# A change to a kernel

A Trainium2 kernel in raw Bass. Each change is traced through the code before it is run; then its result is given, and at the end why.

## The inputs

From the reference program:

~~~python
D_MODEL = 1024
BATCH = 1
SEQ = 512
DEPTH = 2
HEAD_DIM = 64
BLOCK = 128
A_Q_HEADS = 8
A_KV_HEADS = 2
A_WINDOW = 128
B_Q_HEADS = 8
B_KV_HEADS = 2
CMP_LEN = 32
CMP_STRIDE = 16
CMP_HIDDEN = 128
SLC_LEN = 64
N_SLC = 16
N_LOCAL_SLC = 2
B_WINDOW = 512
D_FF = 2816
CONV_WIDTH = 3
ROPE_THETA = 10000.0
EPS = 1e-6
TINY = 1e-30
A_WIDTH = A_Q_HEADS * HEAD_DIM
A_KV_WIDTH = A_KV_HEADS * HEAD_DIM
B_WIDTH = B_Q_HEADS * HEAD_DIM
B_KV_WIDTH = B_KV_HEADS * HEAD_DIM
N_NSA_GATES = 3 * B_Q_HEADS
IN_SIZES = (A_WIDTH, A_KV_WIDTH, A_KV_WIDTH,
            B_WIDTH, B_KV_WIDTH, B_KV_WIDTH, B_KV_WIDTH, B_KV_WIDTH, B_KV_WIDTH, B_KV_WIDTH,
            N_NSA_GATES, D_MODEL, D_MODEL)
IN_COLS = sum(IN_SIZES)
SSM_HEAD_DIM = 64
SSM_HEADS = D_MODEL // SSM_HEAD_DIM
SSM_WIDTH = SSM_HEADS * SSM_HEAD_DIM
SSM_GROUPS = 2
SSM_STATE = 128
SSM_CONV = 7
SSM_CHUNK = 128
ATTN_HEAD_DIM = 64
ATTN_HEADS = D_MODEL // ATTN_HEAD_DIM
ATTN_KV_HEADS = ATTN_HEADS // 4
WINDOW = 128
def setup_inputs(seed=0):
    out = dict(first_inputs(seed))
    for name, value in second_inputs(seed + 1).items():
        if name != "x":
            out[name + "_2"] = value
    return out
def setup_inputs(seed=0):
    import zlib
    import numpy as np
    out = dict(_drawn_inputs(seed))
    spreads = {}
    factors = {'cmp_b1': 3.645,
     'ffn_conv_b': 4.15,
     'conv_b_2': 8.0,
     'd_skip_2': 2.67,
     'attn_sink_2': 8.0,
     'ffn_conv_b_2': 8.0,
     'rel_bias_2': 2.743}
    for name, (base, spread) in spreads.items():
        noise = np.random.default_rng([zlib.crc32(name.encode()), seed]).standard_normal(out[name].shape)
        drawn = base * np.exp(spread * noise) if base else spread * noise
        out[name] = __import__('jax').numpy.asarray(drawn.astype(out[name].dtype))
    for name, factor in factors.items():
        out[name] = (out[name] * factor).astype(out[name].dtype)
    return out
~~~

## The kernel

This version passes the check below. Parts that the changes do not touch are left out, as marked.

~~~python
from contextlib import ExitStack
import concourse.bass as bass
import numpy as np
from concourse import mybir
F32 = mybir.dt.float32
F32R = mybir.dt.float32r
I32 = mybir.dt.int32
ALU = mybir.AluOpType
ACT = mybir.ActivationFunctionType
AX = mybir.AxisListType
P = 128
S = 512
NB = S // P
D = 1024
DT = D // P
HD = 64
DEPTH = 2
# ... lines 18 to 22 left out
FT = FF // P
KD = FT // 2
N_IN = 33
T_BR = N_IN
T_OUT1 = T_BR + 8
T_OUT2 = N_IN
T_UP = 49
T_DOWN = T_UP + 2 * FT
N_TILES = T_DOWN + 2 * DT
N_SLOTS = N_TILES + 1
N_WIDE = T_DOWN
CREDIT = 2
ROT_CONV = 7
C_ID, C_ROT, C_MEAN, C_ONE, C_CAUS, C_BAND, C_CMP = 0, 128, 256, 384, 512, 1024, 1280
C_TRIF, C_TRIB, C_STRF, C_STRB, C_INVF = 1408, 1536, 1664, 1792, 1920
# ... lines 38 to 42 left out
class Stage:
    def __init__(self, sem, name, known):
        self.sem, self.name, self.known = sem, name, known
        self.count, self.i, self.per, self.layer = 0, 0, 0, 0
    def begin(self, layer):
        self.layer, self.count = layer * self.known.get((self.name, "total"), 1), 0
    def end(self):
        self.known[self.name, "total"] = self.count
    def tick(self):
        self.count += 1
        return self.sem, 1
    def so_far(self):
        return self.sem, self.layer + self.i * self.per + self.count
    def mark(self, key):
        self.known[self.name, key] = (self.count, self.per)
    def each(self, key, first, per, n):
        self.known[self.name, key] = (first, per)
        self.count = max(self.count, first + (n - 1) * per)
    def at(self, layer, key, i=0):
        count, per = self.known.get((self.name, key), (1, 1))
        return self.sem, layer * self.known.get((self.name, "total"), 1) + i * per + count
def rolled(eng, n, body, stages, peel=0):
    starts = [s.count for s in stages]
    for s, start in zip(stages, starts):
        s.per = s.known.get((s.name, "per", start), 1)
    for i in range(peel):
        for s, start in zip(stages, starts):
            s.count = start
            s.i = i
        body(i)
    with eng.Fori(peel, n) as i:
        for s, start in zip(stages, starts):
            s.count, s.i = start, i
        body(i)
    for s, start in zip(stages, starts):
        per = s.count - start
        s.known[s.name, "per", start] = per
# ... lines 80 to 86 stand in the diff
PAR1 = 16 * 5
SSD = [(d, c if d == 0 else NB - 1 - c, g) for d in range(2) for c in range(NB) for g in range(2)]
# ... lines 89 to 92 left out
KEEPS = [x for x, (d, c, g) in enumerate(SSD) if not last_chunk(d, c)]
OFFS = [x for x, (d, c, g) in enumerate(SSD) if not first_chunk(d, c)]
# ... lines 95 to 98 left out
def build(nc, a, known):
    with ExitStack() as ctx:
        sems = {n: ctx.enter_context(nc.semaphore(n)) for n in STAGES}
# ... lines 102 to 108 stand in the diff
                "slot_taken", "scores_seen", "swapped")}
        top = [(nc.sbuf_base + 63) // 64 * 64]
        def fixed(name, shape, dt=F32):
            h = nc.alloc_sbuf_tensor_at(name, shape, dt, offset=top[0])
# ... lines 113 to 119 stand in the diff
        WH = fixed("WH", [P, 2, KD, P], F32R)
        WL = fixed("WL", [P, 2, KD, P], F32R)
        CON = fixed("CON", [P, N_CONST])
# ... lines 123 to 128 left out
        W2C = fixed("W2C", [P, 2, HD])
        DTK = nc.alloc_sbuf_tensor_at("DTK", [P, NB, 32], F32, offset=w2c_at)
# ... lines 131 to 136 stand in the diff
        def reg(name, kb, shape, dt=F32, base=None):
            return nc.alloc_sbuf_tensor_at(name, shape, dt, offset=(region if base is None else base) + int(kb * 1024))
# ... lines 139 to 145 stand in the diff
        K3 = reg("K3", 24, [P, 3, S])
# ... lines 147 to 151 left out
        CB = reg("CB", 76, [P, 2, S])
        CBS = reg("CBS", 80, [P, 2, S])
        PTS1 = reg("PTS1", 84, [P, 2, S])
        STG = reg("STG", 88, [P, 2, S])
# ... lines 156 to 165 left out
        Y1 = reg("Y1", 68, [P, DT, S])
# ... lines 167 to 173 left out
        YF = reg("YF", 88, [P, DT, S])
        XBC = reg("XBC", 0, [P, 12, S])
        Z = reg("Z", 24, [P, DT, S])
        Q2 = reg("Q2", 40, [P, DT, S])
# ... lines 178 to 186 left out
        XT = reg("XT", 56, [P, NB, D])
        BT = reg("BT", 72, [P, NB, 2 * P])
        A2 = reg("A2", 76, [P, 2, 8, P])
        MM = reg("MM", 84, [P, 2, 8, P])
        CE = reg("CE", 92, [P, 2, 8, P])
# ... lines 192 to 199 stand in the diff
        RELB = reg("RELB", 2, [P, 16])
# ... lines 201 to 207 left out
        MEAN = CON[:, C_MEAN:C_MEAN + P]
# ... lines 209 to 212 left out
        TRI = [CON[:, C_TRIF:C_TRIF + P], CON[:, C_TRIB:C_TRIB + P]]
# ... lines 214 to 219 stand in the diff
        def used(ph, l, n):
            return l * N_SLOTS + (ph * DEPTH * N_SLOTS + CREDIT + n + 1)
        def ready(ph, l, n):
            return l * (2 * N_SLOTS) + (ph * DEPTH * N_SLOTS + CREDIT + n + 1) * 2
# ... lines 224 to 427 left out
        NBANK = 2
        def norm_act(act, l, n, tiles, waits, scale=1.0, part=0):
            N = norm[n]
            if not part:
                N["sq"].begin(l)
                N["rs"].begin(l)
            for t, src in enumerate(tiles):
                waits(t)
                if t >= 2:
                    act.wait_ge(*N["pe"].at(l, (part, t - 2)))
                elif part:
                    act.wait_ge(*N["pe"].at(l, (part - 1, len(tiles) - 2 + t)))
                nc.scalar.activation(SQ[:, t % 2, :], src, ACT.Square).then_inc(*N["sq"].tick())
                N["sq"].mark((part, t))
            act.wait_ge(*N["pe"].at(l, (part, len(tiles) - 1)))
            if part:
                act.wait_ge(*N["dve"].at(l, ("ri", part - 1)))
            nc.scalar.activation(RS[:, :], B[NBANK][:, :], ACT.Sqrt, bias=EPSB,
                                 scale=scale).then_inc(*N["rs"].tick())
            N["rs"].mark(part)
# ... lines 448 to 493 stand in the diff
        xt = [X[:, t, :] for t in range(DT)]
        hh = [HH[:, t, :] for t in range(DT)]
        hl = [HL[:, t, :] for t in range(DT)]
# ... lines 497 to 501 left out
                sp.wait_ge(sem["w_split"], ready(ph, l, n - 2))
# ... lines 503 to 517 left out
        def _(pool):
            pool.sem_inc(sem["w_split"], 2 * CREDIT)
            def split(ph, l, n, slot, width, more=0):
                per = [N_SLOTS // 2, N_SLOTS // 2 - 1][slot]
                pool.wait_ge(sem[f"raw{slot}"], l * (16 * per) + loads(ph, per, n, slot))
                pool.wait_ge(sem["tile_used"], used(ph, l, n - 2))
                pool.sem_inc(sem["slot_taken"], 1)
                nc.gpsimd.tensor_scalar(flat(WH, slot)[:, 0:width], RAW[:, slot, 0:width], 1.0, 1.0, ALU.mult,
                                        ALU.mult).then_inc(sem["w_split"], 1)
                pool.wait_ge(sem["w_split"], ready(ph, l, n) - 1)
                nc.gpsimd.tensor_tensor(flat(WL, slot)[:, 0:width], RAW[:, slot, 0:width],
                                        flat(WH, slot)[:, 0:width].bitcast(F32),
                                        ALU.subtract).then_inc(sem["w_split"], 1 + more)
            def loads(ph, per, n, slot):
# ... lines 532 to 549 stand in the diff
            def product(out, slot, wk, xh, xl, ks, start, stop):
                n = len(ks)
                for j, k in enumerate(ks):
                    for p, (w, x) in enumerate(((WH, xh), (WH, xl), (WL, xh))):
                        last = nc.tensor.matmul(out, w[:, slot, wk + j, :], x[:, k, :],
                                                start=start and j == 0 and p == 0, stop=stop and j == n - 1 and p == 2)
                return last
            def tile(ph, l, n, slot, bank, xh, xl, ks=range(8), start=True, stop=True, more=0):
                pe.wait_ge(sem["w_split"], ready(ph, l, n))
                product(B[bank][:, :], slot, 0, xh, xl, list(ks), start, stop).then_inc(sem["tile_used"], 1 + more)
            def quarter(ph, l, part, first, bank, dv, key):
                n, q = first + part // 4, part % 4
                if q == 0:
                    pe.wait_ge(sem["w_split"], ready(ph, l, n))
                    if part >= 8:
                        pe.wait_ge(*dv.at(l, (key, part // 4 - 2)))
# ... lines 566 to 589 stand in the diff
                    for m in range(2):
                        n0 = i * 4 + (T_DOWN + 2 * m)
                        if not first:
                            pe.wait_ge(*st_read.at(l, ("down", m), i - 1))
                        tile(ph, l, n0, T_DOWN % 2, m, GH, GL, range(KD), True, False)
# ... lines 595 to 600 stand in the diff
                body(n - 1, last=True)
# ... lines 602 to 608 left out
            with pe.Fori(0, DEPTH) as l:
                norm_pe(pe, l, "pre1", DT)
                me, ac, dv = st["in1_pe"], st["in1_act"], st["in1_dve"]
# ... lines 612 to 661 left out
                def cmp_turn(i):
# ... lines 663 to 668 left out
                    last.then_inc(*cm.tick())
# ... lines 670 to 680 stand in the diff
                        hidden()
# ... lines 682 to 700 left out
                def branches(i):
                    for j in range(2):
# ... lines 703 to 706 left out
                        pe.wait_ge(sem["w_split"], ready(0, l, n))
                        product(B[2 * j][:, :], slot, 0, HH, HL, [0, 1, 2, 3], True, True)
                        product(B[2 * j + 1][:, :], slot, 4, HH, HL, [4, 5, 6, 7], True, True)\
                            .then_inc(sem["tile_used"], 1)
                rolled(pe, 4, branches, [], peel=1)
                pe.wait_ge(*st["br_dve"].at(l, ("low", 1), 3))
                def out1(i):
                    for j in range(2):
                        n = i * 2 + (T_OUT1 + j)
# ... lines 716 to 727 stand in the diff
                me.begin(l)
                def post2(n):
                    p = POST2.index(n)
                    pe.wait_ge(*ac.at(l, ("copied", n)))
                    if p >= 2:
                        pe.wait_ge(*dv.at(l, ("read", POST2[p - 2])))
# ... lines 734 to 737 left out
# ... lines 738 to 748 stand in the diff
# ... lines 749 to 777 left out
                me, ac, dv = st["ssd_pe"], st["ssd_act"], st["ssd_dve"]
                me.begin(l)
                pe.wait_ge(*st["tok_act"].at(l, 9))
                def decays(x):
# ... lines 782 to 788 stand in the diff
                        last = nc.tensor.matmul(B[h][:, :], STR[d],
                                                A2[:, x % 2, 4 * h:4 * h + 4, :].rearrange("p h l -> p (h l)"),
# ... lines 791 to 814 left out
                for x, (d, c, g) in enumerate(SSD):
                    off, keep = not first_chunk(d, c), not last_chunk(d, c)
# ... lines 817 to 822 stand in the diff
                    if x:
                        pe.wait_ge(*dv.at(l, ("y", x - 1)))
# ... lines 825 to 831 left out
                    if keep:
                        pe.wait_ge(*dv.at(l, ("dsx", x)))
                        if (dx := last_keep(x)) is not None:
                            pe.wait_ge(*dv.at(l, ("state", dx)))
                        nc.tensor.matmul(B[7][:, :], BT[:, c, g * P:(g + 1) * P],
                                         DSX[:, x % 2, :, :].rearrange("p h d -> p (h d)"), start=True,
# ... lines 838 to 857 stand in the diff
        @block.scalar
        def _(act):
# ... lines 860 to 880 left out
                            act.wait_ge(sem["tile_used"], used(ph, l, n))
# ... lines 882 to 905 left out
            with act.Fori(0, DEPTH) as l:
# ... lines 907 to 963 left out
                    act.wait_ge(sem["tile_used"], used(0, l, n))
# ... lines 965 to 992 left out
                        act.wait_ge(sem["tile_used"], used(0, l, 17 + k))
# ... lines 994 to 999 left out
                act.wait_ge(sem["tile_used"], used(0, l, N_IN - 1))
# ... lines 1001 to 1006 left out
                me, dv = st["br_act"], st["br_dve"]
# ... lines 1008 to 1018 left out
                def out1(i):
                    for j in range(2):
# ... lines 1021 to 1032 stand in the diff
                for k in ("sq", "rs", "hi"):
                    norm["fpre1"][k].end()
# ... lines 1035 to 1037 left out
                def down1(i):
                    for m in range(2):
# ... lines 1040 to 1051 stand in the diff
                act.dma_start(ROWS[:, :], a["rows2"][l].partition_broadcast(P)).then_inc(sem["par2"], 16)
# ... lines 1053 to 1060 left out
                me, pe, dv = st["in2_act"], st["in2_pe"], st["in2_dve"]
# ... lines 1062 to 1065 left out
                for n in range(13):
                    act.wait_ge(sem["tile_used"], used(1, l, n))
                    src = B[n % 2][:, :]
# ... lines 1069 to 1098 left out
                        act.wait_ge(sem["tile_used"], used(1, l, i * 2 + (13 + j)))
# ... lines 1100 to 1119 left out
                        act.wait_ge(sem["tile_used"], used(1, l, 25 + k))
# ... lines 1121 to 1129 left out
                for x in range(10):
                    act.wait_ge(*pe.at(l, x))
                    dst = XT[:, :, x * P:(x + 1) * P] if x < 8 else BT[:, :, (x - 8) * P:(x - 7) * P]
                    nc.scalar.activation(dst, B[x % 2][:, :].rearrange("p (b c) -> p b c", b=NB),
# ... lines 1134 to 1139 stand in the diff
                    off, keep = not first_chunk(d, c), not last_chunk(d, c)
                    act.wait_ge(*pe.at(l, ("seg", x)))
# ... lines 1142 to 1153 left out
                    if off:
                        act.wait_ge(*pe.at(l, ("cum", x)))
                        for h in range(2):
                            nc.scalar.activation(CE[:, x % 2, 4 * h:4 * h + 4, :].rearrange("p h l -> p (h l)"),
# ... lines 1158 to 1170 stand in the diff
                             lambda t, part=part: act.wait_ge(*st["ysplit_dve"].at(l, ("z", 4 * part + t))),
                             scale=2.0, part=part)
# ... lines 1173 to 1182 stand in the diff
            norm["last"]["sq"].end()
            norm["last"]["rs"].end()
            act.wait_ge(*norm["last"]["dve"].at(0, "out"))
            act.dma_start(a["out"], X[:, :, :]).then_inc(sem["y_out"], 16)
            act.wait_ge(sem["y_out"], 16)
        @block.vector
        def _(dve):
# ... lines 1190 to 1244 left out
                            dve.wait_ge(sem["tile_used"], used(ph, l, i * 4 + (T_UP + 2 * q + 1)))
# ... lines 1246 to 1367 left out
                        dve.wait_ge(sem["tile_used"], used(0, l, i * 2 + (T_BR + j)))
# ... lines 1369 to 1407 left out
            with dve.Fori(0, DEPTH) as l:
# ... lines 1409 to 1484 left out
                me, pe, ac = st["ssd_dve"], st["ssd_pe"], st["ssd_act"]
                me.begin(l)
# ... lines 1487 to 1517 stand in the diff
                                        DCS[:, x % 2, 0, :].unsqueeze(2).broadcast_to([P, 8, HD]),
                                        ALU.mult).then_inc(*me.tick())
# ... lines 1520 to 1526 stand in the diff
                    if off:
                        dve.wait_ge(*ac.at(l, ("cum", x)))
                        if keep:
                            V.tensor_copy(DCS[:, x % 2, 1, :], CE[:, x % 2, :, end]).then_inc(*me.tick())
# ... lines 1531 to 1535 left out
                def results(x):
# ... lines 1537 to 1551 left out
                    if keep:
# ... lines 1553 to 1560 left out
                            V.tensor_tensor(hst, hst, b7, ALU.add).then_inc(*me.tick())
# ... lines 1562 to 1571 stand in the diff
                results(len(SSD) - 1)
# ... lines 1573 to 1575 left out
                dve.wait_ge(*st["ssd_dve"].so_far())
                dve.wait_ge(*st["z_dve"].so_far())
                for t in range(8):
# ... lines 1579 to 1589 stand in the diff
                    norm_ri(dve, l, "grp2", part)
# ... lines 1591 to 1594 left out
                me = st["out2_dve"]
# ... lines 1596 to 1602 stand in the diff
                rolled(dve, DT // 2, out2, [me])
                me.end()
                dve.wait_ge(*st["out2_dve"].at(l, ("x", 1), DT // 2 - 1))
# ... lines 1606 to 1614 left out
                        dve.wait_ge(sem["tile_used"], used(1, l, i * 4 + (T_DOWN + 2 * m + 1)))
# ... lines 1616 to 1667 left out
def tiles(w, cols):
    k = w.shape[0] // P
    w = w[:, cols] if cols is not None else w
    m = w.shape[1] // P
    return w.reshape(k, P, m, P).transpose(2, 1, 0, 3).reshape(m, P, k * P)
# ... lines 1673 to 1678 left out
def lay_out(x):
# ... lines 1680 to 1688 left out
    at = np.cumsum([0, 512, 128, 128, 512, 128, 128, 128, 128, 128, 128, 24, 1024, 1024])
# ... lines 1690 to 1692 left out
    for l in range(DEPTH):
        w = x["w_in"][l]
        parts = [tiles(w, np.concatenate([ksb, kwb, ka, vsb, vwb, va, kcb, vcb])), tiles(pad_cols(w[:, gate]), None),
                 tiles(w, np.concatenate([qb[pair1], qa[pair1], ga, gb]))]
# ... lines 1697 to 1711 left out
                               zip([0, 1024, 2560, 2592, 3616, 3872], [1024, 2560, 2592, 3616, 3872, 4128]))
# ... lines 1713 to 1719 stand in the diff
                       .reshape(2 * DT, P, KD * P))
# ... lines 1721 to 1729 left out
    ins.update(wide0=np.stack(wide[0]), wide1=np.stack(wide[1]), deep0=np.stack(deep[0]), deep1=np.stack(deep[1]),
               p1=np.stack(p1), p2=np.stack(p2), w1c=np.stack([np.stack(w) for w in w1c]), w2c=np.stack(w2c))
# ... lines 1732 to 1740 left out
        before = dict(known)
# ... lines 1742 to 1752 left out
~~~

## The check

Each version is built for the chip and then run in the instruction-level simulator with its race detector on. The run must end, and the outputs must be finite and agree with the reference within bounds. A version can fail by a data race, a semaphore race, a deadlock, NaN or inf, wrong values, a read of memory that it has not written, or a refusal by the build. The simulator fills memory that was never written with NaN and refuses most reads of bytes that still belong to an earlier tile.

## Change 1, to the kernel above

~~~diff
--- before.py
+++ after.py
@@ -80,7 +80,7 @@
         s.count, s.i, s.per = start + n * per, 0, 0
 STAGES = """in1_act in1_pe in1_dve cmp_dve cmp_pe cmp_act att1_pe att1_act att1_dve gate1_act osplit_act
 osplit_dve br_dve br_act out1_act up1_act up1_dve down1_act post_dve in2_act in2_pe in2_dve conv_act
-conv_dve silu_act z_act z_dve tok_pe tok_act att2_pe att2_act att2_dve ssd_pe ssd_act ssd_dve ysplit_act
+conv_dve silu_act z_act z_dve tok_pe tok_act att2_pe att2_act att2_dve ssd_pe ssd_act ssd_dve ssd_pool ysplit_pool ysplit_act
 ysplit_dve out2_dve up2_act up2_dve down2_dve once_dve once_act once_pe""".split()
 POST = [0, 1, 2, 3, 4, 5] + list(range(8, 17))
 POST2 = [2, 3, 12]
@@ -102,7 +102,7 @@
         st = {n: Stage(s, n, known) for n, s in sems.items()}
         def norm_stages(name):
             return {k: Stage(ctx.enter_context(nc.semaphore(f"{name}_{k}")), f"{name}_{k}", known)
-                    for k in ("sq", "pe", "rs", "dve", "hi")}
+                    for k in ("sq", "pe", "rs", "dve", "hi", "pool")}
         norm = {n: norm_stages(n) for n in ("pre1", "post1", "fpre1", "fpost1", "pre2", "grp2", "fpre2", "last")}
         sem = {n: ctx.enter_context(nc.semaphore(n)) for n in
                ("raw0", "raw1", "w_split", "tile_used", "consts", "x_in", "par1", "par2", "v_out", "v_in", "y_out", "layer_done",
@@ -113,7 +113,6 @@
             top[0] += (int(np.prod(shape[1:])) * 4 + 63) // 64 * 64
             return h
         X = fixed("X", [P, DT, S])
-        hh_at = top[0]
         HH = fixed("HH", [P, DT, S], F32R)
         HL = fixed("HL", [P, DT, S], F32R)
         RAW = fixed("RAW", [P, 2, KD * P])
@@ -131,6 +130,7 @@
         ADT = fixed("ADT", [P, NB, 32])
         ROWS = fixed("ROWS", [P, 48])
         SMALL = fixed("SMALL", [P, 128])
+        CBM = fixed("CBM", [P, P])
         region = top[0]
         usable = nc.sbuf_usable_end - region
         assert usable >= 112 * 1024, usable
@@ -139,7 +139,7 @@
         SQ = reg("SQ", 104, [P, 2, S])
         RS = reg("RS", 108, [P, S])
         RI = reg("RI", 110, [P, S])
-        H32 = reg("H32", 92, [P, 2, S])
+        H32 = reg("H32", 88, [P, 4, S])
         QA = reg("QA", 0, [P, 4, S])
         QR = reg("QR", 8, [P, 4, S])
         QB = reg("QB", 16, [P, 4, S])
@@ -192,8 +192,6 @@
         XDT = reg("XDT", 100, [P, 2, 8, HD])
         DSX = reg("DSX", 104, [P, 2, 8, HD])
         HST = reg("HST", 108, [P, 2, 8, HD])
-        CBM = nc.alloc_sbuf_tensor_at("CBM", [P, 2, P], F32, offset=hh_at + 1024)
-        DCS = nc.alloc_sbuf_tensor_at("DCS", [P, 2, 2, 8], F32, offset=hh_at + 2048)
         YMH = reg("YMH", 56, [P, DT, S], F32R)
         YML = reg("YML", 72, [P, DT, S], F32R)
         ONEHOT = reg("ONEHOT", 0, [P, S])
@@ -214,6 +212,7 @@
         STR = [CON[:, C_STRF:C_STRF + P], CON[:, C_STRB:C_STRB + P]]
         SUMS, MINS, RR, TS, ES = (SMALL[:, 8 * k:8 * k + 8] for k in range(5))
         CMN, CSM = (SMALL[:, 40 + 16 * k:56 + 16 * k] for k in range(2))
+        DCS = SMALL[:, 40:72].rearrange("p (x k h) -> p x k h", x=2, k=2)
         NSNK = SMALL[:, 72:88]
         AROW = SMALL[:, 88:120]
         B = [ctx.enter_context(nc.psum_tensor(f"bank{k}", [P, S], F32)) for k in range(8)]
@@ -448,46 +447,84 @@
         def norm_end(*stages):
             for s in stages:
                 s.end()
-        def norm_pe(pe, l, n, count, parts=1):
+        def norm_pe(pe, l, n, count):
+            norm[n]["pe"].begin(l)
+            norm_sums(pe, l, n, count, 0)
+            norm[n]["pe"].end()
+        def norm_sums(pe, l, n, count, part):
             N = norm[n]
-            N["pe"].begin(l)
-            for part in range(parts):
-                for t in range(count):
-                    pe.wait_ge(*N["sq"].at(l, (part, t)))
-                    if part and t == 0:
-                        pe.wait_ge(*N["rs"].at(l, part - 1))
-                    nc.tensor.matmul(B[NBANK][:, :], MEAN, SQ[:, t % 2, :], start=t == 0,
-                                     stop=t == count - 1).then_inc(*N["pe"].tick())
-                    N["pe"].mark((part, t))
-            N["pe"].end()
+            for t in range(count):
+                pe.wait_ge(*N["sq"].at(l, (part, t)))
+                if part and t == 0:
+                    pe.wait_ge(*N["rs"].at(l, part - 1))
+                nc.tensor.matmul(B[NBANK][:, :], MEAN, SQ[:, t % 2, :], start=t == 0,
+                                 stop=t == count - 1).then_inc(*N["pe"].tick())
+                N["pe"].mark((part, t))
         def norm_ri(dve, l, n, part=0):
             N = norm[n]
             dve.wait_ge(*N["rs"].at(l, part))
             nc.vector.reciprocal(RI[:, :], RS[:, :]).then_inc(*N["dve"].tick())
             N["dve"].mark(("ri", part))
             dve.wait_ge(*N["dve"].so_far())
+        def low(eng, l, n, t, lows, his, part, stage):
+            N = norm[n]
+            eng.wait_ge(*N["hi"].at(l, (part, t)))
+            eng.tensor_tensor(lows[t], H32[:, t % 4, :], his[t].bitcast(F32), ALU.subtract).then_inc(*N[stage].tick())
+            N[stage].mark(("low", part, t))
+        def low_at(l, n, t, part=0):
+            N = norm[n]
+            return N["pool" if t in on_pool(n, part) else "dve"].at(l, ("low", part, t))
+        def on_pool(n, part):
+            return () if (n, part) == ("grp2", 0) else (0, 2) if n == "grp2" else (0, 2, 3, 5, 6)
         def split_dve(dve, l, n, tiles, gains, lows, his, part=0):
             N = norm[n]
-            def low(t):
-                dve.wait_ge(*N["hi"].at(l, (part, t)))
-                nc.vector.tensor_tensor(lows[t], H32[:, t % 2, :], his[t].bitcast(F32),
-                                        ALU.subtract).then_inc(*N["dve"].tick())
-                N["dve"].mark(("low", part, t))
             for t, src in enumerate(tiles):
-                if t >= 2 or part:
-                    dve.wait_ge(*N["dve"].so_far())
-                nc.vector.scalar_tensor_tensor(H32[:, t % 2, :], src, gains[t], RI[:, :], ALU.mult,
+                if t >= 4:
+                    dve.wait_ge(*low_at(l, n, t - 4, part))
+                elif part:
+                    dve.wait_ge(*low_at(l, n, t, part - 1))
+                nc.vector.scalar_tensor_tensor(H32[:, t % 4, :], src, gains[t], RI[:, :], ALU.mult,
                                                ALU.mult).then_inc(*N["dve"].tick())
                 N["dve"].mark(("h32", part, t))
-                if t:
-                    low(t - 1)
-            low(len(tiles) - 1)
+                if t and t - 1 not in on_pool(n, part):
+                    low(nc.vector, l, n, t - 1, lows, his, part, "dve")
+            low(nc.vector, l, n, len(tiles) - 1, lows, his, part, "dve")
+        def split_pool(pool, l, n, lows, his, part=0):
+            for t in on_pool(n, part):
+                low(nc.gpsimd, l, n, t, lows, his, part, "pool")
         def split_act(act, l, n, his, part=0):
             N = norm[n]
             for t, hi in enumerate(his):
                 act.wait_ge(*N["dve"].at(l, ("h32", part, t)))
-                nc.scalar.activation(hi, H32[:, t % 2, :], ACT.Copy).then_inc(*N["hi"].tick())
+                nc.scalar.activation(hi, H32[:, t % 4, :], ACT.Copy).then_inc(*N["hi"].tick())
                 N["hi"].mark((part, t))
+        def along_act(act, l, n, i, j, src):
+            N = norm[n]
+            if not isinstance(i, int):
+                act.wait_ge(*N["pe"].at(l, ("along", j), i - 1))
+            nc.scalar.activation(SQ[:, j, :], src, ACT.Square).then_inc(*N["sq"].tick())
+            N["sq"].mark(("along", j))
+        def along_begin(l, n, which):
+            N = norm[n][which]
+            N.begin(l)
+            if which == "pe":
+                N.each(("along", 0), 1, 2, 4)
+                N.each(("along", 1), 2, 2, 4)
+        def along_pe(pe, l, n, i, j):
+            N = norm[n]
+            if isinstance(i, int) and (i, j) == (0, 0):
+                return
+            pi, pj = (i, 0) if j else (i - 1, 1)
+            pe.wait_ge(*N["sq"].at(l, ("along", pj), pi))
+            nc.tensor.matmul(B[NBANK][:, :], MEAN, SQ[:, pj, :], start=isinstance(i, int) and (i, j) == (0, 1),
+                             stop=isinstance(i, int) and i == 4).then_inc(N["pe"].sem, 1)
+        def along_rs(act, l, n):
+            N = norm[n]
+            N["rs"].begin(l)
+            act.wait_ge(*N["pe"].at(l, ("along", 1), 3))
+            nc.scalar.activation(RS[:, :], B[NBANK][:, :], ACT.Sqrt, bias=EPSB).then_inc(*N["rs"].tick())
+            N["rs"].mark(0)
+            N["rs"].end()
         EPSB = EPS
         gain1 = lambda c: [P1[:, c + t, :] for t in range(DT)]
         gain2 = lambda c: [P2[:, c + t, :] for t in range(DT)]
@@ -532,18 +569,83 @@
                 return (n - slot) * 8 + (ph * DEPTH * per * 16 + 16)
             def flat(w, slot):
                 return w[:, slot, :, :].rearrange("p k m -> p (k m)")
-            for ph in range(2):
-                with pool.Fori(0, DEPTH) as l:
-                    with pool.Fori(0, N_WIDE // 2) as i:
-                        for j in range(2):
-                            split(ph, l, i * 2 + j, j, 8 * P)
-                    n = N_WIDE - 1
-                    split(ph, l, n, n % 2, 8 * P)
-                    split(ph, l, n + 1, (n + 1) % 2, KD * P)
-                    with pool.Fori(0, (2 * DT - 2) // 2) as i:
-                        for j in range(2):
-                            split(ph, l, i * 2 + (T_DOWN + 1 + j), (T_DOWN + 1 + j) % 2, KD * P)
-                    split(ph, l, N_TILES - 1, (N_TILES - 1) % 2, KD * P, more=2)
+            def one(ph, l, n):
+                split(ph, l, n, n % 2, 8 * P)
+            def pairs(ph, l, lo, hi):
+                with pool.Fori(lo // 2, hi // 2) as i:
+                    for j in range(2):
+                        split(ph, l, i * 2 + j, j, 8 * P)
+                if hi % 2:
+                    one(ph, l, hi - 1)
+            def norm_lows(l, n):
+                norm[n]["pool"].begin(l)
+                split_pool(pool, l, n, hl, hh)
+                norm[n]["pool"].end()
+            def ffn(ph, l, N):
+                one(ph, l, T_UP + 1)
+                norm_lows(l, N)
+                one(ph, l, T_UP + 2)
+                pairs(ph, l, T_UP + 3, N_WIDE)
+                n = N_WIDE
+                split(ph, l, n, n % 2, KD * P)
+                with pool.Fori(0, (2 * DT - 2) // 2) as i:
+                    for j in range(2):
+                        split(ph, l, i * 2 + (T_DOWN + 1 + j), (T_DOWN + 1 + j) % 2, KD * P)
+                split(ph, l, N_TILES - 1, (N_TILES - 1) % 2, KD * P, more=2)
+            with pool.Fori(0, DEPTH) as l:
+                one(0, l, 0)
+                one(0, l, 1)
+                norm_lows(l, "pre1")
+                pairs(0, l, 2, T_UP + 1)
+                ffn(0, l, "fpre1")
+            with pool.Fori(0, DEPTH) as l:
+                one(1, l, 0)
+                one(1, l, 1)
+                norm_lows(l, "pre2")
+                pairs(1, l, 2, T_OUT2 + 1)
+                one(1, l, T_OUT2 + 1)
+                me, pe, ys = st["ssd_pool"], st["ssd_pe"], st["ysplit_pool"]
+                me.begin(l)
+                ys.begin(l)
+                pool.wait_ge(*st["tok_act"].at(l, 9))
+                def spread(x):
+                    d, c, g = SSD[x]
+                    if x >= 2:
+                        pool.wait_ge(*pe.at(l, ("cum", x - 2) if x - 2 in OFFS else ("seg", x - 2)))
+                    nc.gpsimd.tensor_tensor(A2[:, x % 2, :, :], TRI[d].unsqueeze(1).broadcast_to([P, 8, P]),
+                                    ADT[:, c, d * 16 + g * 8:d * 16 + g * 8 + 8].unsqueeze(2).broadcast_to([P, 8, P]),
+                                    ALU.mult).then_inc(*me.tick())
+                    me.mark(("a2", x))
+                spread(0)
+                for x, (d, c, g) in enumerate(SSD):
+                    if x + 1 < len(SSD):
+                        spread(x + 1)
+                    if x >= 2:
+                        pool.wait_ge(*pe.at(l, ("y", x - 2)))
+                    if x >= 2 and x - 2 in KEEPS:
+                        pool.wait_ge(*st["ssd_dve"].at(l, ("dsx", x - 2)))
+                    xs = XT[:, c, g * 512:(g + 1) * 512].rearrange("p (h d) -> p h d", d=HD)
+                    nc.gpsimd.tensor_tensor(XDT[:, x % 2, :, :], xs,
+                                    DTK[:, c, d * 16 + g * 8:d * 16 + g * 8 + 8].unsqueeze(2).broadcast_to([P, 8, HD]),
+                                    ALU.mult).then_inc(*me.tick())
+                    me.mark(("xdt", x))
+                    if x < 8:
+                        pool.wait_ge(*st["ysplit_act"].at(l, ("hi", x)))
+                        nc.gpsimd.tensor_tensor(HL[:, x, :], Q2[:, x, :], HH[:, x, :].bitcast(F32),
+                                                ALU.subtract).then_inc(*ys.tick())
+                        ys.mark(("low", x))
+                me.end()
+                ys.end()
+                one(1, l, T_OUT2 + 2)
+                one(1, l, T_OUT2 + 3)
+                N = norm["grp2"]["pool"]
+                N.begin(l)
+                split_pool(pool, l, "grp2", [YML[:, 4 + t, :] for t in range(4)], [YMH[:, 4 + t, :] for t in range(4)],
+                           part=1)
+                N.end()
+                one(1, l, T_OUT2 + 4)
+                pairs(1, l, T_OUT2 + 5, T_UP + 1)
+                ffn(1, l, "fpre2")
         @block.tensor
         def _(pe):
             pe.sem_inc(sem["tile_used"], CREDIT)
@@ -566,24 +668,28 @@
                 last = product(B[bank(n)][:, :], n % 2, 2 * q, HH, HL, [2 * q, 2 * q + 1], q == 0, q == 3)
                 if q == 3:
                     last.then_inc(sem["tile_used"], 1)
-            def first_tile(ph, l, N, xh, xl):
-                pe.wait_ge(sem["w_split"], ready(ph, l, 0 if N.startswith("pre") else T_UP))
+            def first_tiles(ph, l, N):
+                n = 0 if N.startswith("pre") else T_UP
+                pe.wait_ge(sem["w_split"], ready(ph, l, n + 1))
                 for k in range(8):
-                    pe.wait_ge(*norm[N]["dve"].at(l, ("low", 0, k)))
-                    last = product(B[0][:, :], 0 if N.startswith("pre") else T_UP % 2, k, xh, xl, [k], k == 0, k == 7)
-                last.then_inc(sem["tile_used"], 1)
+                    pe.wait_ge(*low_at(l, N, k))
+                    for j in range(2):
+                        last = product(B[j][:, :], (n + j) % 2, k, HH, HL, [k], k == 0, k == 7)
+                        if k == 7:
+                            last.then_inc(sem["tile_used"], 1)
             def up(ph, l, N, ac, dv):
                 def body(i):
                     for j in range(4):
                         n = i * 4 + (T_UP + j)
-                        if isinstance(i, int) and j == 0:
-                            first_tile(ph, l, N, HH, HL)
+                        if isinstance(i, int) and j < 2:
+                            if j == 0:
+                                first_tiles(ph, l, N)
                             continue
                         if not isinstance(i, int):
                             pe.wait_ge(*dv.at(l, ("read", j), i - 1))
                         tile(ph, l, n, (T_UP + j) % 2, j, HH, HL)
                 rolled(pe, FT // 2, body, [], peel=1)
-            def down_all(ph, l, st_g, st_read):
+            def down_all(ph, l, st_g, st_read, along=lambda i, m: None):
                 pe.wait_ge(*st_g.at(l, ("low", 1), FT // 2 - 1))
                 n = DT // 2
                 def body(i, first=False, last=False):
@@ -595,6 +701,7 @@
                         pe.wait_ge(sem["w_split"], ready(ph, l, n0 + 1))
                         product(B[m][:, :], 1 - T_DOWN % 2, 0, GH, GL, list(range(KD, FT)), False, True)\
                             .then_inc(sem["tile_used"], 2 if last and m == 1 else 1)
+                        along(i, m)
                 body(0, first=True)
                 with pe.Fori(1, n - 1) as i:
                     body(i)
@@ -670,11 +777,11 @@
                     cm.mark(("t", i))
                 for n in range(17):
                     if n == 0:
-                        first_tile(0, l, "pre1", HH, HL)
+                        first_tiles(0, l, "pre1")
                         continue
                     if n >= 2:
                         pe.wait_ge(*ac.at(l, ("copied", n - 2)))
-                    tile(0, l, n, n % 2, n % 2, HH, HL)
+                        tile(0, l, n, n % 2, n % 2, HH, HL)
                     if n - 1 in POST:
                         post(n - 1)
                     if n == 11:
@@ -716,12 +823,17 @@
                         if not isinstance(i, int):
                             pe.wait_ge(*st["out1_act"].at(l, ("out", j), i - 1))
                         tile(0, l, n, (T_OUT1 + j) % 2, j, MXH, MXL)
+                        along_pe(pe, l, "post1", i, j)
+                along_begin(l, "post1", "pe")
                 rolled(pe, 4, out1, [], peel=1)
-                norm_pe(pe, l, "post1", DT)
+                along_pe(pe, l, "post1", 4, 0)
+                norm["post1"]["pe"].end()
                 norm_pe(pe, l, "fpre1", DT)
                 up(0, l, "fpre1", st["up1_act"], st["up1_dve"])
-                down_all(0, l, st["up1_dve"], st["down1_act"])
-                norm_pe(pe, l, "fpost1", DT)
+                along_begin(l, "fpost1", "pe")
+                down_all(0, l, st["up1_dve"], st["down1_act"], lambda i, m: along_pe(pe, l, "fpost1", i, m))
+                along_pe(pe, l, "fpost1", 4, 0)
+                norm["fpost1"]["pe"].end()
             with pe.Fori(0, DEPTH) as l:
                 norm_pe(pe, l, "pre2", DT)
                 me, ac, dv = st["in2_pe"], st["in2_act"], st["in2_dve"]
@@ -738,11 +850,11 @@
                     me.mark(("post", n))
                 for n in range(13):
                     if n == 0:
-                        first_tile(1, l, "pre2", HH, HL)
+                        first_tiles(1, l, "pre2")
                         continue
                     if n >= 2:
                         pe.wait_ge(*ac.at(l, ("copied", n - 2)))
-                    tile(1, l, n, n % 2, n % 2, HH, HL)
+                        tile(1, l, n, n % 2, n % 2, HH, HL)
                     if n - 1 in POST2:
                         post2(n - 1)
                 post2(12)
@@ -782,7 +894,7 @@
                     d, c, g = SSD[x]
                     ts = slice(c * P, (c + 1) * P)
                     off, keep = not first_chunk(d, c), not last_chunk(d, c)
-                    pe.wait_ge(*dv.at(l, ("a2", x)))
+                    pe.wait_ge(*st["ssd_pool"].at(l, ("a2", x)))
                     if x:
                         pe.wait_ge(*ac.at(l, ("seg", x - 1)))
                     for h in range(2):
@@ -817,6 +929,7 @@
                     if x + 1 < len(SSD):
                         decays(x + 1)
                     pe.wait_ge(*dv.at(l, ("mm", x)))
+                    pe.wait_ge(*st["ssd_pool"].at(l, ("xdt", x)))
                     if off:
                         pe.wait_ge(*dv.at(l, ("ce", x)))
                         pe.wait_ge(*dv.at(l, ("state", x - 2)))
@@ -838,20 +951,34 @@
                                          stop=True).then_inc(*me.tick())
                         me.mark(("st", x))
                 me.end()
-                norm_pe(pe, l, "grp2", 4, parts=2)
-                pe.wait_ge(*st["ysplit_dve"].at(l, ("low", 7)))
-                pe.wait_ge(*norm["grp2"]["dve"].at(l, ("low", 1, 3)))
+                norm["grp2"]["pe"].begin(l)
+                pe.wait_ge(*st["ysplit_pool"].at(l, ("low", 7)))
+                pe.wait_ge(*st["ysplit_act"].at(l, ("hi", 7)))
+                pe.wait_ge(*dv.at(l, ("y", 15)))
+                def sums(part):
+                    norm_sums(pe, l, "grp2", 4, part)
                 def out2(i):
+                    first = isinstance(i, int)
+                    n = i * 4 + T_OUT2
                     for m in range(2):
-                        n = i * 4 + (T_OUT2 + 2 * m)
-                        if not isinstance(i, int):
+                        if first and m == 1:
+                            sums(0)
+                        if not first:
                             pe.wait_ge(*st["out2_dve"].at(l, ("x", m), i - 1))
-                        tile(1, l, n, T_OUT2 % 2, m, YMH, YML, range(8), True, False)
-                        pe.wait_ge(sem["w_split"], ready(1, l, n + 1))
-                        product(B[m][:, :], 1 - T_OUT2 % 2, 0, HH, HL, list(range(8)), False, True)\
-                            .then_inc(sem["tile_used"], 1)
+                        tile(1, l, n + m, (T_OUT2 + m) % 2, m, HH, HL, range(8), True, False)
+                    if first:
+                        sums(1)
+                        norm["grp2"]["pe"].end()
+                        for t in range(4):
+                            pe.wait_ge(*low_at(l, "grp2", t, 0))
+                            pe.wait_ge(*low_at(l, "grp2", t, 1))
+                    for m in range(2):
+                        tile(1, l, n + (2 + m), (T_OUT2 + m) % 2, m, YMH, YML, range(8), False, True)
+                        along_pe(pe, l, "fpre2", i, m)
+                along_begin(l, "fpre2", "pe")
                 rolled(pe, DT // 2, out2, [], peel=1)
-                norm_pe(pe, l, "fpre2", DT)
+                along_pe(pe, l, "fpre2", 4, 0)
+                norm["fpre2"]["pe"].end()
                 up(1, l, "fpre2", st["up2_act"], st["up2_dve"])
                 down_all(1, l, st["up2_dve"], st["down2_dve"])
             norm_pe(pe, 0, "last", DT)
@@ -1021,12 +1148,13 @@
                         act.wait_ge(sem["tile_used"], used(0, l, i * 2 + (T_OUT1 + j)))
                         nc.scalar.activation(Y1[:, i * 2 + j, :], B[j][:, :], ACT.Copy).then_inc(*me.tick())
                         me.mark(("out", j))
-                rolled(act, 4, out1, [me])
-                me.end()
-                act.wait_ge(*st["out1_act"].at(l, ("out", 1), 3))
-                norm_act(act, l, "post1", [Y1[:, t, :] for t in range(DT)], lambda t: None)
+                        act.wait_ge(*me.so_far())
+                        along_act(act, l, "post1", i, j, Y1[:, i * 2 + j, :])
+                along_begin(l, "post1", "sq")
+                rolled(act, 4, out1, [me, norm["post1"]["sq"]], peel=1)
+                me.end()
                 norm["post1"]["sq"].end()
-                norm["post1"]["rs"].end()
+                along_rs(act, l, "post1")
                 norm_act(act, l, "fpre1", xt, lambda t: act.wait_ge(*norm["post1"]["dve"].at(l, ("x", t))))
                 norm["fpre1"]["hi"].begin(l)
                 split_act(act, l, "fpre1", hh)
@@ -1040,12 +1168,13 @@
                         act.wait_ge(sem["tile_used"], used(0, l, i * 4 + (T_DOWN + 2 * m + 1)))
                         nc.scalar.activation(YF[:, i * 2 + m, :], B[m][:, :], ACT.Copy).then_inc(*me.tick())
                         me.mark(("down", m))
-                rolled(act, DT // 2, down1, [me])
-                me.end()
-                act.wait_ge(*st["down1_act"].at(l, ("down", 1), DT // 2 - 1))
-                norm_act(act, l, "fpost1", [YF[:, t, :] for t in range(DT)], lambda t: None)
+                        act.wait_ge(*me.so_far())
+                        along_act(act, l, "fpost1", i, m, YF[:, i * 2 + m, :])
+                along_begin(l, "fpost1", "sq")
+                rolled(act, DT // 2, down1, [me, norm["fpost1"]["sq"]], peel=1)
+                me.end()
                 norm["fpost1"]["sq"].end()
-                norm["fpost1"]["rs"].end()
+                along_rs(act, l, "fpost1")
             with act.Fori(0, DEPTH) as l:
                 act.wait_ge(sem["layer_done"], l + (DEPTH + 1))
                 act.dma_start(P2[:, :, 0], a["p2"][l]).then_inc(sem["par2"], 16)
@@ -1134,6 +1263,13 @@
                                          ACT.Copy).then_inc(*me.tick())
                     me.mark(x)
                 me.end()
+                me = st["ysplit_act"]
+                me.begin(l)
+                act.wait_ge(sem["tile_used"], used(1, l, N_IN - 1))
+                for t in range(8):
+                    nc.scalar.activation(HH[:, t, :], Q2[:, t, :], ACT.Copy).then_inc(*me.tick())
+                    me.mark(("hi", t))
+                me.end()
                 me, pe, dv = st["ssd_act"], st["ssd_pe"], st["ssd_dve"]
                 me.begin(l)
                 for x, (d, c, g) in enumerate(SSD):
@@ -1158,13 +1294,6 @@
                                                  B[2 + h][:, :], ACT.Exp).then_inc(*me.tick())
                         me.mark(("cum", x))
                 me.end()
-                me = st["ysplit_act"]
-                me.begin(l)
-                act.wait_ge(*st["ssd_dve"].at(l, ("y", 15)))
-                for t in range(8):
-                    nc.scalar.activation(HH[:, t, :], Q2[:, t, :], ACT.Copy).then_inc(*me.tick())
-                    me.mark(("hi", t))
-                me.end()
                 norm["grp2"]["hi"].begin(l)
                 for part in range(2):
                     norm_act(act, l, "grp2", [XBC[:, 4 * part + t, :] for t in range(4)],
@@ -1173,10 +1302,16 @@
                     split_act(act, l, "grp2", [YMH[:, 4 * part + t, :] for t in range(4)], part=part)
                 for k in ("sq", "rs", "hi"):
                     norm["grp2"][k].end()
-                norm_act(act, l, "fpre2", xt, lambda t: act.wait_ge(*st["out2_dve"].at(l, ("x", t % 2), t // 2)))
+                def squares(i):
+                    for j in range(2):
+                        act.wait_ge(*st["out2_dve"].at(l, ("x", j), i))
+                        along_act(act, l, "fpre2", i, j, X[:, i * 2 + j, :])
+                along_begin(l, "fpre2", "sq")
+                rolled(act, 4, squares, [norm["fpre2"]["sq"]], peel=1)
+                along_rs(act, l, "fpre2")
                 norm["fpre2"]["hi"].begin(l)
                 split_act(act, l, "fpre2", hh)
-                for k in ("sq", "rs", "hi"):
+                for k in ("sq", "hi"):
                     norm["fpre2"][k].end()
                 up_act(l, 1, False)
             norm_act(act, 0, "last", xt, lambda t: act.wait_ge(*st["down2_dve"].at(DEPTH - 1, ("down", t % 2), t // 2)))
@@ -1487,31 +1622,18 @@
                 dve.wait_ge(*st["tok_act"].at(l, 9))
                 def w():
                     dve.wait_ge(*me.so_far())
-                def spread(x):
-                    d, c, g = SSD[x]
-                    if x >= 2:
-                        dve.wait_ge(*pe.at(l, ("cum", x - 2) if x - 2 in OFFS else ("seg", x - 2)))
-                    V.tensor_tensor(A2[:, x % 2, :, :], TRI[d].unsqueeze(1).broadcast_to([P, 8, P]),
-                                    ADT[:, c, d * 16 + g * 8:d * 16 + g * 8 + 8].unsqueeze(2).broadcast_to([P, 8, P]),
-                                    ALU.mult).then_inc(*me.tick())
-                    me.mark(("a2", x))
                 def factors(x):
                     d, c, g = SSD[x]
                     ts = slice(c * P, (c + 1) * P)
                     off, keep = not first_chunk(d, c), not last_chunk(d, c)
                     dve.wait_ge(*pe.at(l, ("cb", x)))
-                    if x >= 2:
-                        dve.wait_ge(*pe.at(l, ("y", x - 2)))
+                    if x:
                         w()
-                    V.tensor_tensor(CBM[:, x % 2, :], B[4][:, 0:P], TRI[d], ALU.mult).then_inc(*me.tick())
+                    V.tensor_tensor(CBM[:, :], B[4][:, 0:P], TRI[d], ALU.mult).then_inc(*me.tick())
                     me.mark(("cbm", x))
-                    xs = XT[:, c, g * 512:(g + 1) * 512].rearrange("p (h d) -> p h d", d=HD)
-                    V.tensor_tensor(XDT[:, x % 2, :, :], xs,
-                                    DTK[:, c, d * 16 + g * 8:d * 16 + g * 8 + 8].unsqueeze(2).broadcast_to([P, 8, HD]),
-                                    ALU.mult).then_inc(*me.tick())
-                    w()
                     if keep:
                         dve.wait_ge(*ac.at(l, ("dcs", x)))
+                        dve.wait_ge(*st["ssd_pool"].at(l, ("xdt", x)))
                         if x >= 2 and x - 2 in KEEPS:
                             dve.wait_ge(*pe.at(l, ("st", x - 2)))
                         V.tensor_tensor(DSX[:, x % 2, :, :], XDT[:, x % 2, :, :],
@@ -1520,7 +1642,7 @@
                         me.mark(("dsx", x))
                     dve.wait_ge(*ac.at(l, ("seg", x)))
                     V.tensor_tensor(MM[:, x % 2, :, :], MM[:, x % 2, :, :],
-                                    CBM[:, x % 2, :].unsqueeze(1).broadcast_to([P, 8, P]),
+                                    CBM[:, :].unsqueeze(1).broadcast_to([P, 8, P]),
                                     ALU.mult).then_inc(*me.tick())
                     me.mark(("mm", x))
                     end = P - 1 if d == 0 else 0
@@ -1562,10 +1684,7 @@
                         else:
                             V.tensor_copy(hst, b7).then_inc(*me.tick())
                         me.mark(("state", x))
-                spread(0)
                 for x in range(len(SSD)):
-                    if x + 1 < len(SSD):
-                        spread(x + 1)
                     factors(x)
                     if x:
                         results(x - 1)
@@ -1579,11 +1698,6 @@
                     V.scalar_tensor_tensor(XBC[:, t, :], XBC[:, t, :], 0.5, Z[:, t, :], ALU.mult,
                                            ALU.mult).then_inc(*me.tick())
                     me.mark(("z", t))
-                for t in range(8):
-                    dve.wait_ge(*ac.at(l, ("hi", t)))
-                    V.tensor_tensor(HL[:, t, :], Q2[:, t, :], HH[:, t, :].bitcast(F32),
-                                    ALU.subtract).then_inc(*me.tick())
-                    me.mark(("low", t))
                 me.end()
                 norm["grp2"]["dve"].begin(l)
                 for part in range(2):
@@ -1596,7 +1710,7 @@
                 me.begin(l)
                 def out2(i):
                     for m in range(2):
-                        dve.wait_ge(sem["tile_used"], used(1, l, i * 4 + (T_OUT2 + 2 * m + 1)))
+                        dve.wait_ge(sem["tile_used"], used(1, l, i * 4 + (T_OUT2 + 2 + m)))
                         V.tensor_tensor(X[:, i * 2 + m, :], X[:, i * 2 + m, :], B[m][:, :],
                                         ALU.add).then_inc(*me.tick())
                         me.mark(("x", m))
@@ -1713,7 +1827,8 @@
         parts = [tiles(w, np.concatenate([k, v, q[pair2]])), tiles(pad_cols(w[:, dt]), None),
                  tiles(w, np.concatenate([xbc, z]))]
         wo = np.concatenate([x["w_out_2"][l][:1024], x["w_out_2"][l][1024:][pair2]])
-        parts.append(tiles(wo, None).reshape(DT, P, 2, D).transpose(0, 2, 1, 3).reshape(2 * DT, P, D))
+        parts.append(tiles(wo, None).reshape(DT // 2, 2, P, 2, D)[:, :, :, ::-1]
+                     .transpose(0, 3, 1, 2, 4).reshape(2 * DT, P, D))
         parts.append(tiles(x["w_up_2"][l], order))
         wide[1].append(np.concatenate(parts))
         deep[1].append(tiles(x["w_down_2"][l], None).reshape(DT, P, 2, KD * P).transpose(0, 2, 1, 3)
~~~

### Trace

1. The diff, in order.
- STAGES gains `ssd_pool` and `ysplit_pool`. Each norm gains a "pool" stage.
- `CBM` leaves the HH bytes, shrinks from [P, 2, P] to one [P, P] fixed buffer. `DCS` becomes SMALL columns 40 to 71. `H32` goes from 2 slots at 92 KiB to 4 slots at 88 KiB.
- Norm helpers: PE sums are split out, some low halves move to GpSimd, and an "along" form squares and sums into bank 2 inside the output loops.
- Pool: the split loops are rewritten, and A2, XDT, HL (from Q2) and norm lows are added.
- PE: `first_tiles` handles two tiles, banks 0 and 1. out2 is reordered to HH tiles, grp2 sums, then YMH tiles.
- ACT: squares are interleaved, and the Q2 to HH copies move before the SSD.
- DVE: A2, XDT and the Q2 lows go away. `factors` changes its waits. out2 waits on a new tile index.
- Host: the w_out_2 tiles are reordered.

2. Pool tile counts. T_UP is 49. With FT = 22, as the input D_FF = 2816 gives, N_WIDE = T_DOWN = 93.
- Phase 0: 0, 1, then `pairs(2, 50)` gives 2..49, then 50, 51. `pairs(52, 93)` gives 52..91 and 92. Then come 93, 94..107 and 108. Each tile appears once.
- Phase 1: 0, 1, 2..33, 34, 35, 36, 37, 38..49, then the same tail. Each tile appears once, with slot n % 2 throughout.

3. Can pool and PE block each other at the first tiles? `first_tiles` needs tile 50 at `ready(ph, l, n + 1)`. Pool splits 50 before `norm_lows`, needing only `used(48)`, the last phase-0 out1 tile (phase 1: the last out2 tile). Pool then waits for "hi" from ACT, which depends on the norm and not on tile 51. For phase-1 out2, pool splits 33 and 34 before the SSD. Tiles 35 and 36 need 33 and 34 used, which PE does before waiting for the grp2 lows. No cycle is found.

4. `tile(...)` is now inside `if n >= 2`. At n = 0 `first_tiles` issues both tiles. At n = 1 nothing is issued and `post(0)` is still reached. At n = 2 the wait is for copied 0, then bank 0. Tile 0 and tile 1 each increment `tile_used` once, at k = 7, so the count is kept.

5. Along counts. PE's first call returns at (0, 0). The call at (0, 1) sums square (0, 0) with start and increments to 1; the call at (1, 0) sums square (0, 1) and reaches 2. The last call, (4, 0), sums square (3, 1) with stop and reaches 8. The declared marks are (1, 2) and (2, 2), so square (3, 1) is 3*2+2 = 8, as `along_rs` expects. ACT reuses SQ[:, j] at i only after the sum of (i-1, j). In `down_all`, the i = 3 body gives neither start nor stop. The bank-2 group is apart from banks 0 and 1, so no start clears its written-bits.

6. H32 slots. h32 at t = 4 waits for low 0 (pool), and t = 5 for low 1 (DVE). For grp2 part 0 `on_pool` is empty, so part 1 waits on DVE marks that exist. In part 1 pool does 0 and 2, and DVE does 1 and 3. [P, 4, S] is 8 KiB, 88 to 96; YML ends at 88 and YF is at 88 to 104. YF is consumed before the next norm. The 88 to 92 bytes also touch MM, but grp2's h32 follows y 15 on DVE.

7. HH and HL before the SSD. ACT waits `used(1, l, N_IN - 1)`, so all readers of the old HH and HL are done. Pool's HL write waits on `("hi", x)`. CBM no longer lies in HH. Q2's last writer is in left-out lines, as is any earlier DVE use of the A2 and XDT bytes, which pool now writes after only `tok_act` 9. Neither is decided here.

8. out2 order. PE starts banks 0 and 1 with tiles 33 and 34, then closes them with 35 and 36. DVE waits `T_OUT2 + 2 + m`, that is 35 and 36. The host order per pair is reversed half first, then m, giving HH half for both m and then the other half. That agrees with `xh` being HH first.

9. Pool's XDT. PE waits `("xdt", x)` before y. DVE waits for the same before DSX. Pool's rewrite at x waits y x-2, and dsx x-2 when it exists. Both reader sets are covered, so XDT closes.

10. DVE `factors`, neighbours of the removed block. Before, the order was CBM write, XDT write, `w()`, then DSX, then MM. `w()` is `dve.wait_ge(*me.so_far())`, and it covered both products. The diff removes XDT together with that `w()`. The new order is:
- `if x: w()`
- `V.tensor_tensor(CBM[:, :], B[4][:, 0:P], TRI[d], ALU.mult)`
- `if keep:` waits and DSX
- `dve.wait_ge(*ac.at(l, ("seg", x)))`
- `V.tensor_tensor(MM..., CBM[:, :]...)`, which reads the CBM bytes just written.

The remaining `w()` is before the CBM write, so it covers the read of CBM at x-1, not the write at x.

11. Does another wait imply the CBM write is complete? Take x = 6, SSD = (0, 3, 0), the last chunk of the forward direction. Keep is false, so CBM and MM are adjacent on DVE with only the seg wait between. ACT's seg 6 follows `pe.at(l, ("seg", 6))`. PE's seg 6 is issued in `decays(6)` after `("a2", 6)` and ACT's seg 5, and needs no CBM of 6. PE's wait for mm 6 comes later. Some ACT lines between are left out, but the product they make is the decay written to MM, and nothing printed connects it to CBM of 6.

12. Do the keep cases help? At x = 0 the waits are dcs 0 and xdt 0. Pool's xdt 0 waits on `tok_act` and the pe marks only, never on cbm. A DSX instruction sits between, but it is not a semaphore wait. The non-keep trips 6, 7, 14 and 15 lack even that.

13. Is one engine's program order enough? The Trainium skill's page "VectorE: DVE Perf Modes" says no: the DRAIN does not make a same-engine read-after-write safe, and a following op with no semaphore can read the writer's tail stale. CBM is 128 columns, and the first heads of MM read all of them. The edit itself adds `if x: w()` for the single-buffered CBM, yet the read after the write lost its own wait.

14. DCS in SMALL: 32 columns, 40 to 71, short of NSNK at 72. The rearrangement is 2x2x8. It aliases CMN and CSM, softmax scratch, whose uses are in left-out lines. CON, TRI and ADT are SBUF operands, so the pool operands are legal; none is in PSUM. HL as an F32R output from GpSimd has the same form as WL.

15. Weighing. Counts, slot reuse, the bank-2 group and the tile order close. The write of CBM followed by its read in the MM product, on VectorE with no wait, stands on every schedule and is met in the first SSD trips. The ordering of pool's A2 and XDT against earlier DVE work is only possible. The forecast is that the race detector reports two accesses to CBM that nothing orders.

Verdict before the run: it fails with a data race (chance of passing: 13 in 100).

### Result

The version failed with a data race.

~~~text
RaceCondition: Single-core race (core 0)
READ(CBM_65) without proper synchronization with prior op WRITE(CBM_65) which is DVE instruction #1739, but this READ is only synchronized with DVE instructions through #1738.
Prior Instruction I-15459 : DVE TensorTensor wait:S[ssd_pe]>=R[DVE_tmp_15456] out=[dt.float32@CBM_65_set:[[128, 128], [1, 128]]] in=[dt.float32@bank4_set:[[512, 128], [1, 128]], dt.float32@CON_55_set+1408:[[1921, 128], [1, 128]]] op=AluOpType.mult  update:S[ssd_dve]++1
Current Instruction I-15472 : DVE TensorTensor wait:S[ssd_act]>=R[DVE_tmp_15469] out=[dt.float32@MM_117_set:[[2048, 128], [1, 1024]]] in=[dt.float32@MM_117_set:[[2048, 128], [1, 1024]], dt.float32@CBM_65_set:[[128, 128], [0, 8], [1, 128]]] op=AluOpType.mult  update:S[ssd_dve]++1
~~~

## Trying a fix

Steps 10 to 13 found it: WRITE(CBM_65) is DVE #1739, the CBM product; the MM product reads `CBM[:, :]` synchronized only through #1738. The removed `w()` had ordered them. A repair must put a wait or an explicit drain between both products for every x, keep or not.

~~~diff
--- before.py
+++ after.py
@@ -1642,4 +1642,5 @@
                         me.mark(("dsx", x))
                     dve.wait_ge(*ac.at(l, ("seg", x)))
+                    w()
                     V.tensor_tensor(MM[:, x % 2, :, :], MM[:, x % 2, :, :],
                                     CBM[:, :].unsqueeze(1).broadcast_to([P, 8, P]),
~~~

The new `w()` waits for the ssd_dve count that includes the CBM product of the same x, so MM reads finished bytes. It adds no increment, no space and no wait on another engine, so no count shifts and no cycle arises. The remaining risk is a later fault the first one hid, in the aliased DCS, grp2 lows or reordered out2; the printed waits there appear to close, so passing is likely. Chance of passing: 85 in 100.

The patched version passed the check.

The run confirms that with the second `w()` the check finds nothing more in this version; it was not run on a chip. The patch cures the fault. In trips with keep `w()` also waits for `DSX`, which MM does not read; a wait on the `("cbm", x)` mark would order just the pair. No part of the change is given up. For the aliased `DCS` the printed waits could not show that they close, because the uses of `CMN` and `CSM` are in left-out lines.

## Why change 1 failed

The check asks that a product which reads what an earlier product on the same engine wrote come after a wait, direct or through other engines, that implies the write, or after an explicit drain. The message reports a pair without one. The Trainium skill's VectorE page says that the DRAIN does not make such a read safe and that a semaphore does. Before the change the `w()` after `XDT` supplied it for `CBM` too.

On a chip the harm is unclear. That page says one intervening DVE op removes the staleness, which `DSX` provides in keep trips. In trips 6, 7, 14 and 15 the two are adjacent, but the read starts at column 0 and comes to the tail only after the columns before it. Not run.

The trace in hindsight. The forecast before the first run was right, by the right cause. Step 10 decided it, and steps 11 to 13 tested the other waits and program order. Recounted: tiles 0 to 108 once each per phase, the last along mark 3*2+2 = 8, `YML` ending at 88 KiB, `DCS` in columns 40 to 71, trips without keep 6, 7, 14 and 15.

Step 12 gives `xdt` 0 waits on pe marks that it does not have: in the printed code those waits begin at x = 2, and its conclusion stands without them. Step 13 omits that the same page lets one intervening DVE op remove the stale read. Step 6 does not name `STG`, which also lies at 88 to 92 KiB, and it rests on left-out lines for the uses of `STG` and `YF`. Steps 7 and 14 rest on left-out lines for the earlier uses of `Q2`, `A2`, `XDT`, `CMN` and `CSM`, and step 11 partly on left-out ACT lines. The patched version keeps all those placements and only adds `w()`, which settles the doubts for the check alone.

To carry over. When an edit removes a wait, as here with a product that moves to another engine, list every earlier write that the wait also covered, and find the wait or chain of waits that now stands between each such write and its reader.
